# A change to a kernel

A Trainium2 kernel in raw Bass. Each change is traced through the code before it is run; then its result is given, and at the end why.

## The inputs

From the reference program:

~~~python
D_MODEL = 1024
BATCH = 1
SEQ = 1024
DEPTH = 1
GRID_W = 64
EPS = 1e-6
ATTN_HEADS = 8
ATTN_KV_HEADS = 2
ATTN_HEAD_DIM = 64
ATTN_WIDTH = ATTN_HEADS * ATTN_HEAD_DIM
KV_WIDTH = ATTN_KV_HEADS * ATTN_HEAD_DIM
Q_BLOCK = 128
ROPE_THETA = 10000.0
MLSTM_HEADS = 4
MLSTM_HEAD_DIM = 128
MLSTM_WIDTH = MLSTM_HEADS * MLSTM_HEAD_DIM
MLSTM_CHUNK = 64
CONV_WIDTH = 5
N_GATES = 4 * MLSTM_HEADS
FORGET_BIAS_LO = 3.0
FORGET_BIAS_HI = 6.0
MIX_WIDTH = ATTN_WIDTH + MLSTM_WIDTH
IN_PROJ_WIDTH = ATTN_WIDTH + 2 * KV_WIDTH + 4 * MLSTM_WIDTH + N_GATES
FFN_HIDDEN = 256 * ((8 * D_MODEL + 3 * 256 - 1) // (3 * 256))
HEAD_DIM = 64
MIX_WIDTH_2 = D_MODEL
FOX_HEADS = (MIX_WIDTH_2 // 2) // HEAD_DIM
SWA_Q_HEADS = (MIX_WIDTH_2 // 2) // HEAD_DIM
SWA_KV_HEADS = 2
SWA_GROUP = SWA_Q_HEADS // SWA_KV_HEADS
WINDOW = 128
RMS_EPS = 1e-6
FOX_W = FOX_HEADS * HEAD_DIM
SWA_W = SWA_Q_HEADS * HEAD_DIM
SWA_KV_W = SWA_KV_HEADS * HEAD_DIM
_drawn_inputs = setup_inputs
def setup_inputs(seed=0):
    out = dict(first_inputs(seed))
    for name, value in second_inputs(seed + 1).items():
        if name != "x":
            out[name + "_2"] = value
    return out
def setup_inputs(seed=0):
    import zlib
    import numpy as np
    out = dict(_drawn_inputs(seed))
    spreads = {}
    factors = {'norm_mix_g': 8.0,
     'q_norm_g': 8.0,
     'k_norm_g': 8.0,
     'conv_b': 200.0,
     'mlstm_norm_g': 33.208,
     'norm_ffn_g': 3.961,
     'final_norm_g': 8.108,
     'sinks_2': 64.0,
     'b_ada_2': 5.733,
     'g_pre_2': 3.399,
     'g_post_2': 13.622}
    for name, (base, spread) in spreads.items():
        noise = np.random.default_rng([zlib.crc32(name.encode()), seed]).standard_normal(out[name].shape)
        drawn = base * np.exp(spread * noise) if base else spread * noise
        out[name] = jnp.asarray(drawn.astype(out[name].dtype))
    for name, factor in factors.items():
        out[name] = (out[name] * factor).astype(out[name].dtype)
    return out
~~~

## The kernel

This version passes the check below. Parts that the changes do not touch are left out, as marked.

~~~python
from contextlib import ExitStack
import numpy as np
import concourse.bass as bass
from concourse import mybir
ALU = mybir.AluOpType
ACT = mybir.ActivationFunctionType
AX_X = mybir.AxisListType.X
F32 = mybir.dt.float32
F32R = mybir.dt.float32r
BF16 = mybir.dt.bfloat16
I32 = mybir.dt.int32
P = 128
D = 1024
T = 1024
HT = 512
KT = D // P
FFN = 2816
FT = FFN // P
# ... lines 19 to 37 left out
ROPE_ORDER = [4, 0, 1, 2, 3]
W_USED = [*IN1_ORDER, *range(23, 31), *range(31, 75), *range(75, 99), *range(31, 75), *range(75, 99),
          *range(99, 105), *range(99, 105), *[W_IN2_AT[x] for x in IN2_ORDER], *range(126, 134), *range(126, 134)]
N_W = len(W_USED)
AT_OUT, AT_GU, AT_DOWN, AT_HALF, AT_IN2, AT_OUT2 = 23, (31, 99), (75, 143), (167, 173), 179, 200
SMALL = {}
_at = 0
for _name, _n in (("b_ada", 48), ("b_ada_2", 24), ("norm_mix_g", 8), ("norm_ffn_g", 8),
                  ("final_norm_g", 8), ("g_pre_2", 8), ("g_post_2", 8), ("qk_g", 5), ("conv_w", 40),
                  ("conv_b", 8), ("gate_b", 1), ("mlstm_norm_g", 4), ("b_fgate", 1), ("sinks", 8),
                  ("eps", 1), ("tiny", 1), ("one", 1), ("half_pi", 1), ("inv_freq", 1), ("rope_sign", 1)):
    SMALL[_name] = (_at, _n)
    _at += _n
N_SMALL = _at
# ... lines 52 to 58 stand in the diff
    "sc p_exp val ln_r inv div "
    "sel_in g_act g_vec g_tr g_cols st_hi st_lo sel_made m_hi m_lo v_tr v_hi v_lo rows_mm rows_made masked decay "
    "s_mm wgt wgt_hi wgt_lo sums num_made den_abs den_ln den_max den_inv num_div num_sum o_sq o_mm o_ln o_r o_n o_done "
    "mix_hi mix_lo xa_in0 xa_in1 x1_made x1_kept silu gmul hid_hi hid_lo xc_in0 xc_in1 x2_made xb_kept "
    "in2_mm y2_out fsel_in pos_in swap_in z_kept ob_kept ob_in sz_in fz_in fg_act fg_vec fg_tr cols_made cum_hi cum_lo ang sines fsel_made rope2 "
    "gate2 mix2_hi mix2_lo post_made xb_in0 xb_in1 y3_out y3_n y3_add out0 out1 ").split()
class Plan:
    def __init__(self):
        self.steps, self.number, self.counts, self.total = [], {}, {}, {}
    def add(self, kind, *which):
        self.counts[(kind, *which)] = dict(self.total)
        self.total[kind] = self.total.get(kind, 0) + 1
        self.number[(kind, *which)] = self.total[kind]
        self.steps.append((kind, *which))
# ... lines 73 to 92 left out
def attention(p, jobs, fill, share, at):
# ... lines 94 to 104 left out
    for i in reversed(range(len(jobs))):
# ... lines 106 to 108 left out
        for n, u in enumerate(maxima):
            slots.setdefault(low + n * (high - low + 1) // len(maxima), []).append(("max", *jobs[i], u))
        end = low - (len(maxima) <= high - low + 1)
    for i, job in enumerate(jobs):
        at_unit.setdefault(first[i] - 2, []).append(("mrow", *job))
        if i >= 3:
            at_unit.setdefault(first[i - 2] - 1, []).append(("qhi", *job))
            at_unit.setdefault(first[i - 2], []).append(("qlo", *job))
# ... lines 117 to 129 left out
    for g, (i, u) in enumerate(units):
# ... lines 131 to 142 left out
        if u == len(units_of(*job)) - 1:
            waiting.append(("take", *job))
# ... lines 145 to 155 left out
def memory(p):
    jobs, now = {}, [0]
    def later(k, *step):
        jobs.setdefault(now[0] + k, []).append(step)
# ... lines 160 to 181 left out
    for part in range(2):
# ... lines 183 to 202 left out
        if d == 1 and h < 3 and kt in (6, 5, 4):
            do(("mhi", h + 1, 6 - kt) if kt > 4 else ("mv", h + 1))
        run_jobs()
    sums(len(M_STEPS) - 1)
    while jobs:
        run_jobs()
def norm_steps(which, n):
    return [("nr", which, n)] + [("nt", which, n, k) for k in range(KT)]
def portions(kind, out, tiles, place, paired=False):
    fill, due = [], []
    halves = [(t, n) for t in tiles for n in range(2)]
    if paired:
        halves[1:3] = halves[2:0:-1]
# ... lines 216 to 223 stand in the diff
            fill.append(steps)
    fill[-1] += due
    return fill
def in2_portions(tiles):
    return portions("proj2", "y2", tiles, lambda t: AT_IN2 + IN2_ORDER.index(t))
def first_block(p):
    fill = portions("proj", "y1", IN1_ORDER, IN1_ORDER.index, True)
    beside = {}
    def put(i, j, *steps):
        beside.setdefault(6 * i + j, []).extend(steps)
    for i, t in enumerate(IN1_ORDER):
        if t < 8:
            put(i + 1, 1, ("conv", t))
# ... lines 237 to 261 left out
    def hook(h, n, u, *steps):
        at.setdefault((("full", h, n), u), []).extend(steps)
    hook(0, 0, 1, *[x for i in sorted(beside) for x in beside[i]])
    hook(2, 0, 2, ("attend", 1))
    hook(2, 0, 4, ("khi", "full", 1))
    hook(2, 0, 6, ("klo", "full", 1))
    hook(3, 0, 2, ("vprep", "full", 1))
    hook(5, 0, 0, ("back", 0))
    for part in range(5):
        hook(6 + part // 4, part // 2 % 2, 4 * (part % 2), ("gate", part))
    p.add("tables")
    attention(p, jobs_of("full"), fill, lambda job: 0.18 if job[1] < 3 else 0.34, at)
    p.add("back", 1)
    p.add("mstart")
# ... lines 276 to 282 stand in the diff
            if n == 1 and j == 0:
                p.add("angle")
            if n == 1 and j == 2:
                p.add("sines")
    p.add("set2")
    turning = [("swap", 0), ("swap", 1)]
    for i in range(5):
        turning += [("rope2", i)] + ([("swap", i + 2)] if i < 3 else [])
    for i, t in enumerate(IN2_ORDER[:9]):
        for steps in in2_portions([t]):
            for step in steps:
                p.add(*step)
        if i == 0:
            p.add("forget")
# ... lines 297 to 309 left out
    def put(kind, h, n, u, *steps):
        at.setdefault(((kind, h, n), u), []).extend(steps)
    for h in range(8):
        before = ("fox", h - 1) if h else ("band", 6)
        put(*before, 0, 1, ("khi", "fox", h), ("klo", "fox", h))
        before = ("fox", h - 1) if h else ("band", 7)
# ... lines 316 to 326 left out
def schedule():
    p = Plan()
    p.add("start")
    p.add("w", 0)
    p.add("ada_rows")
    for step in (("xsq", 0), ("xsq", 1), ("xr", 0), ("xr", 1)):
        p.add(*step)
    for o in range(16):
        p.add("ada", o)
    p.add("mod1")
    p.add("h", 0)
    p.add("w", 1)
    p.add("h", 1)
    first_block(p)
# ... lines 341 to 354 stand in the diff
                    p.add(*extras.pop(0))
            if q % 2:
                p.add("gated", n, q // 2)
# ... lines 358 to 364 stand in the diff
        return [("fr", n)] + [("ft", n, k) for k in range(KT)] + norm_steps("pre", n)
    extras = norm_steps("ffn", 1) + 7 * [("pause",)] + [("cond",)] + [("adal", o) for o in range(48, 51)]
    for o in range(48, 72):
        extras += [("ada", o), ("adal", o + 3) if o + 3 < 72 else ("pause",)]
    gate_up(0, extras)
    down(0)
    gate_up(1, between(0))
    down(1)
    second_block(p, between(1))
    p.add("gate2", 3)
    p.add("mix2")
# ... lines 376 to 382 stand in the diff
            for _ in range(2):
                if finishing:
                    p.add(*finishing.pop(0))
        finishing += [("yr", n)] + [("yt", n, k) for k in range(KT)]
    for step in finishing:
        p.add(*step)
    p.add("end")
    return p
def pieces(q0, q1):
    return [(n, max(q0, n * HT), min(q1, (n + 1) * HT)) for n in range(2) if max(q0, n * HT) < min(q1, (n + 1) * HT)]
def span_of(d, kt):
    return (kt * P, T) if d == 0 else (0, (kt + 1) * P)
def half_of(n):
    return slice(n * HT, (n + 1) * HT)
def tile_of(k):
    return slice(k * P, (k + 1) * P)
def build(nc, a, out):
    plan = schedule()
    no, before = plan.no, plan.before
    with ExitStack() as ctx:
        s = {name: ctx.enter_context(nc.semaphore(name)) for name in SEMAPHORES}
        ps = ctx.enter_context(nc.psum_tensor("ps", [P, 8, HT], F32))
        class Area:
            def __init__(self, start_kb, end_kb):
                self.at, self.end = int(start_kb * K1), int(end_kb * K1)
            def __call__(self, name, shape, dt):
                size = int(np.prod(shape[1:])) * (2 if dt == BF16 else 4)
                t = nc.alloc_sbuf_tensor_at(name, shape, dt, offset=BASE + self.at)
                self.at += (size + 31) // 32 * 32
                assert self.at <= self.end, name
                return t
# ... lines 414 to 422 stand in the diff
        ones = fixed("ones", [P, P], F32)
        pair_ones = fixed("pair_ones", [P, P], F32)
        ident_b = fixed("ident_b", [P, P], BF16)
        band_low = fixed("band_low", [P, 2 * P], BF16)
        up_band = fixed("up_band", [P, 2 * P], BF16)
        band_keep, low_keep = band_low[:, 0:P], band_low[:, P:2 * P]
        up_keep, band_keep_t = up_band[:, 0:P], up_band[:, P:2 * P]
        mod1 = fixed("mod1", [P, 48], F32)
        mod2 = fixed("mod2", [P, 24], F32)
        s_mix = fixed("s_mix", [P, KT], F32)
        s_ffn = fixed("s_ffn", [P, KT], F32)
        s_pre = fixed("s_pre", [P, KT], F32)
        s_post = fixed("s_post", [P, KT], F32)
# ... lines 436 to 454 left out
        h_hi = area("h_hi", [P, KT, T], F32R)
        h_lo = area("h_lo", [P, KT, T], F32R)
# ... lines 457 to 470 left out
        class Buffers:
            def __init__(self, n, k_area, v_area, q_area, p_area):
                self.kk = [k_area[i](f"{n}_kk{i}", [P, T], F32R) for i in range(2)]
# ... lines 474 to 529 left out
        mix_hi = area("mix_hi", [P, KT, T], F32R)
        mix_lo = area("mix_lo", [P, KT, T], F32R)
# ... lines 532 to 537 left out
        h2_hi = [areas[n](f"h2_hi{n}", [P, KT, HT], F32R) for n in range(2)]
        h2_lo = [areas[n](f"h2_lo{n}", [P, KT, HT], F32R) for n in range(2)]
        area = Area(64, 152)
        hid_hi = area("hid_hi", [P, FT, HT], F32R)
        hid_lo = area("hid_lo", [P, FT, HT], F32R)
# ... lines 543 to 566 left out
        mix2_hi = area("mix2_hi", [P, KT, T], F32R)
        mix2_lo = area("mix2_lo", [P, KT, T], F32R)
# ... lines 569 to 585 left out
        def kept(*tiles):
            return 16 * (max(KEPT_ORDER.index(t) for t in tiles) + 1)
        def constants_set(kind, i):
            return 10 if kind != "full" else 2 * (i + 1)
        def q_src(kind, h, n):
            r = half_rows(h)
            return y[r, QA + h // 2, half_of(n)] if kind == "full" else y2[(FQ if kind == "fox" else SQ) + h // 2][r, half_of(n)]
# ... lines 593 to 600 left out
        AUX = [x for x in plan.steps if x[0] in ("vprep", "max", "mrow") or x == ("gate", 3)]
# ... lines 602 to 613 left out
        JOBS = [x[1:] for x in plan.steps if x[0] == "take"]
# ... lines 615 to 629 left out
        def columns_of(kind, h, n, u):
            c, found = 0, []
            for kt, q0, q1 in units_of(kind, h, n)[u]:
                found.append((kt, q0, q1, c if kind == "band" else q0 - n * HT))
# ... lines 634 to 649 left out
        RING = [x for x in plan.steps if x[0] in ("mv", "rows", "wgt") or (x[0] == "mout" and x[2] == 1)]
# ... lines 651 to 670 left out
        FIN = {x: i + 1 for i, x in enumerate([z[1:] for z in plan.steps if z[0] == "mfin"])}
# ... lines 672 to 674 left out
        def tensor(e):
            def three(o, slot, kw, hi, lo, start, stop):
                e.matmul(o, w_hi[slot][:, tile_of(kw)], hi, start=start, stop=False)
                e.matmul(o, w_hi[slot][:, tile_of(kw)], lo, start=False, stop=False)
                return e.matmul(o, w_lo[slot][:, tile_of(kw)], hi, start=False, stop=stop)
            def x_squares(n):
                e.wait_ge(s["const_in"], 48)
                for k in range(KT):
                    e.wait_ge(s["sq_made"], KT * n + k + 1)
                    e.matmul(ps[:, 4 + n, :], ones[:, :], sq[k % 4][:, :], start=(k == 0), stop=(k == KT - 1)).then_inc(s["acc_made"], 1)
            def ones_sum(bank, src):
                e.matmul(ps[:, bank, :], ones[:, :], src, start=True, stop=True).then_inc(s["norm_mm"], 1)
            def proj(t, n, part):
                i, chunk = IN1_ORDER.index(t), no("y1", t, n)
                bank = (chunk - 1) % 2
                if part == 0:
                    e.wait_ge(s["w_lo"], i + 1)
                    if chunk > 2:
                        e.wait_ge(s["y_out"], chunk - 2)
# ... lines 694 to 700 stand in the diff
                e.wait_ge(s["qk_sq"], r + 1)
                if r:
                    e.wait_ge(s["qk_ln"], r)
                for n in range(2):
                    x = e.matmul(ps[:, 6 + n, :], pair_ones[:, :], q_sq[r % 2][:, half_of(n)], start=True, stop=True)
                x.then_inc(s["qk_sum"], 1)
            def aux_free(step):
                if emptied := aux_emptied(step):
                    e.wait_ge(*emptied)
            def vprep(kind, i):
                bank = aux_bank("vprep", kind, i)
                aux_free(("vprep", kind, i))
                e.wait_ge(*v_ready(kind, i))
# ... lines 714 to 716 left out
            def max_unit(kind, h, n, u):
# ... lines 718 to 729 left out
                if kind == "band":
                    for i in range(2):
                        if qt + i == 0:
                            for j, keep in enumerate((band_keep, low_keep)):
                                o = ps[:, bank, j * P:(j + 1) * P]
                                e.matmul(o, q(0), A.kk[kb][:, 0:P], start=True, stop=False, skip_group_check=True)
# ... lines 736 to 738 left out
                        e.matmul(o, q(qt + i), A.kk[kb][:, (qt + i - 1) * P:(qt + i + 1) * P], start=True, stop=False, skip_group_check=True)
                        x = e.matmul(o, ident_b[:, :], band_low[:, :], start=False, stop=True, skip_group_check=True)
                else:
                    k0, k1 = half * HT, min((half + 1) * HT, T if kind == "full" else (qt + 1) * P)
                    x = e.matmul(ps[:, bank, 0:k1 - k0], q(qt), A.kk[kb][:, k0:k1], start=True, stop=(kind == "full"), skip_group_check=True)
# ... lines 744 to 758 left out
            def scores(kind, h, n, u):
# ... lines 760 to 769 left out
                for kt, q0, q1, c in columns_of(kind, h, n, u):
                    keys, q, o = tile_of(kt), slice(q0 - n * HT, q1 - n * HT), ps[:, bank, c:c + q1 - q0]
                    masked = kind == "band" or (kind == "fox" and q0 == kt * P)
                    e.matmul(o, A.kk[kb][:, keys], A.qq[b][:, q], start=True, stop=False, skip_group_check=True)
# ... lines 774 to 821 left out
            def rows(h, d, which):
                bank = ring(("rows", h, d, which))
                for n in range(2):
                    x = e.matmul(ps[:, bank + n, :], sel[:, 4 * d + h, :], (m_stack, nm_stack)[which][:, half_of(n)], start=True, stop=True)
                x.then_inc(s["rows_mm"], 1)
            def weights(h, d, kt):
# ... lines 828 to 853 left out
            def m_out(h, part):
                if part == 1:
                    bank = ring(("mout", h, 1))
                    e.wait_ge(s["o_sq"], h + 1)
                    for n in range(2):
                        x = e.matmul(ps[:, bank + n, :], ones[:, :], y[:, QM + h, half_of(n)], start=True, stop=True)
                    x.then_inc(s["o_mm"], 1)
            def mix():
                e.wait_ge(s["o_done"], 4)
            def wout(m):
                i, bank = AT_OUT + m, 2 * (m % 2)
                e.wait_ge(s["w_lo"], i + 1)
                if m >= 2:
                    e.wait_ge(s["x1_made"], 2 * (m - 1))
                for k in range(KT):
# ... lines 869 to 875 stand in the diff
                e.wait_ge(s["norm_ln"], norm_no("nr", which, n) - 1)
                ones_sum(6, acc1[n][:, :])
            def final_norm(n):
                e.wait_ge(s["acc_made"], sums_before("fr", n))
                e.wait_ge(s["norm_ln"], norm_no("fr", n) - 1)
                ones_sum(6, acc1[n][:, :])
            def gate_up(n, q):
                i, bank = AT_GU[n] + q, q % 4
                e.wait_ge(s["w_lo"], i + 1)
                if q // 2 >= 2:
                    e.wait_ge(s["gmul"], FT * n + q // 2 - 1)
                elif n == 0:
                    e.wait_ge(s["x1_made"], 16)
# ... lines 889 to 895 stand in the diff
                nk = 8 if part < 2 else FT - 16
                e.wait_ge(s["w_lo"], i + 1)
                if part == 0 and (m >= 2 or n):
                    e.wait_ge(s["x2_made"], 8 * n + m - 1)
                if m == 0:
# ... lines 901 to 907 stand in the diff
                e.wait_ge(s["w_lo"], i + 1)
                if 6 * n + j >= 2:
                    e.wait_ge(s["y2_out"], 6 * n + j - 1)
# ... lines 911 to 917 stand in the diff
                bank = (chunk - 1) % 2
                if part == 0:
# ... lines 920 to 926 stand in the diff
                e.wait_ge(s["fg_vec"], 6)
                for kt in range(KT):
                    x = e.transpose(ps[:, 7, kt * 8:(kt + 1) * 8], cum2[:, tile_of(kt)], ident[0:8, 0:8])
                x.then_inc(s["fg_tr"], 1)
            def wout2(n, j):
                i, bank = AT_OUT2 + 8 * n + j, j % 2
                e.wait_ge(s["w_lo"], i + 1)
                if 8 * n + j >= 2:
                    e.wait_ge(s["y3_out"], 8 * n + j - 1)
# ... lines 936 to 942 stand in the diff
                ones_sum(2 + n, acc3[n][:, :])
            work = {"xsq": x_squares, "proj": proj, "rsum": head_squares, "vprep": vprep, "max": max_unit,
                    "mrow": mrow, "sc": scores, "val": values, "gate": gate, "mstart": memory_start, "mv": mv, "rows": rows, "wgt": weights, "msum": m_sums,
                    "mout": m_out, "mix": mix, "wout": wout, "nr": norm, "fr": final_norm, "gu": gate_up, "down": down, "half": half,
                    "proj2": proj2, "cums": cums, "wout2": wout2, "yr": y_norm}
            for kind, *which in plan.steps:
                if kind in work:
                    work[kind](*which)
        def scalar(e):
            def copy(dst, src):
                return e.activation(dst, src, ACT.Copy)
            def exp_tables():
                e.preload_act_table_set("natural_log_exp_and_others")
            def start():
                condition(0)
                exp_tables()
            def condition(n):
                e.wait_ge(s["cond_in"], 16 * (n + 1))
# ... lines 961 to 970 stand in the diff
                    e.wait_ge(s["masks_made"], 5)
                for k in range(KT):
                    if KT * n + k >= 4:
                        e.wait_ge(s["acc_made"], KT * n + k - 3)
                    e.activation(sq[k % 4][:, :], xt[:, k, half_of(n)], ACT.Square).then_inc(s["sq_made"], 1)
            def inverse_root(r, bank, dst):
                e.wait_ge(*((s["norm_mm"], r - 2) if r > 2 else (s["acc_made"], KT * r)))
                e.activation(dst[:, :], ps[:, bank, :], ACT.Ln, bias=col("eps"), scale=1.0 / D).then_inc(s["norm_ln"], 1)
                e.wait_ge(s["norm_ln"], r)
                e.activation(dst[:, :], dst[:, :], ACT.Exp, scale=-0.5).then_inc(s["norm_r"], 1)
            def xr(n):
                inverse_root(norm_no("xr", n), 4 + n, rstd[n])
            def h(n):
                for k in range(KT):
                    e.wait_ge(s["h_pre"], KT * n + k + 1)
                    e.activation(h_hi[:, k, half_of(n)], wide[k % 4][:, :], ACT.Identity, bias=mod1[:, k:k + 1]).then_inc(s["h_hi"], 1)
            def y_out(t, n):
                e.wait_ge(s["w_mm"] if n else s["in1_mm"], IN1_ORDER.index(t) + 1)
                src = ps[:, (no("y1", t, n) - 1) % 2, :]
                if t < 8:
# ... lines 991 to 995 left out
                    copy(conv_from(t)[:, 2 + n * HT:2 + (n + 1) * HT], src).then_inc(s["y_out"], 1)
                elif OM <= t < OM + 4:
                    if n == 0:
                        e.wait_ge(s["qk_rot"], 5)
                    e.activation(y[:, t, half_of(n)], src, ACT.Sigmoid).then_inc(s["y_out"], 1)
                else:
# ... lines 1002 to 1005 left out
                    copy(y[:, t, half_of(n)], src).then_inc(s["y_out"], 1)
# ... lines 1007 to 1021 left out
            def attend(i):
                e.wait_ge(s["m_kept"], kept(QM + 1, QM + 4) if i == 0 else kept(OM, QM + 6))
                copy(A1.v[i][:, :, 64:P], ones[:, 0:64].unsqueeze(1).to_broadcast([P, KT, 64])).then_inc(s["at_set"], 1)
                copy(A1.ka[i][64:65, :].rearrange("p (a b) -> p a b", a=KT),
                     ones[64:65, :].unsqueeze(1).to_broadcast([1, KT, P])).then_inc(s["at_set"], 1)
            def k_high(kind, i):
# ... lines 1028 to 1032 left out
                copy(AB[kind].kk[i % 2][rows_of(i), :], k_src(kind, i)).then_inc(s["kk_hi"], 1)
# ... lines 1034 to 1036 left out
            def q_high(kind, h, n):
# ... lines 1038 to 1042 left out
                copy(AB[kind].qq[job % 3][rows_of(h), :], q_src(kind, h, n)).then_inc(s["q_hi"], 1)
            def mrow(kind, h, n):
# ... lines 1045 to 1049 left out
                if kind == "band":
# ... lines 1051 to 1057 left out
                    copy(sink_h[b2][64:65, :], sink_f[b2][64:65, :]).then_inc(s["sink_h"], 1)
# ... lines 1059 to 1078 left out
            def gate(part):
                gb = col("gate_b")
                if part == 0:
                    e.wait_ge(s["w_mm"], N_IN1)
# ... lines 1083 to 1091 left out
                elif part == 3:
                    for n, (dst, src) in enumerate(((m_stack, m_max), (nm_stack, n_max))):
                        e.wait_ge(s["g_vec"], 7 + n)
                        copy(dst[0:64, :], src[:, :]).then_inc(s["st_hi"], 1)
                    e.wait_ge(s["g_tr"], 1)
                    copy(a_cols[:, :, :, :], ps[:, aux_bank("gate", 3), :].rearrange("p (k d x) -> p k d x", k=KT, d=2)[:, :, :, 0:4]
                         ).then_inc(s["g_cols"], 1)
                    e.wait_ge(s["sel_in"], 16)
                    copy(sel[:, :, :].rearrange("p a b -> p (a b)"), sel_raw[:, :]).then_inc(s["sel_made"], 1)
                    copy(ones_r[:, :], ones[:, :]).then_inc(s["sel_made"], 1)
# ... lines 1102 to 1109 left out
            def m_high(h, part):
# ... lines 1111 to 1113 left out
                copy(hi[h % 2][:, :], y[:, src, :]).then_inc(s["m_hi"], 1)
            def mv(h):
                e.wait_ge(s["v_tr"], h + 1)
                head_free(h)
                copy(vh[h % 2][:, :, :].rearrange("p a b -> p (a b)"), flat(ring_bank(("mv", h)))).then_inc(s["v_hi"], 1)
            def rows(h, d, which):
# ... lines 1120 to 1123 left out
                copy((mb[d], nb)[which][:, :], flat(ring_bank(("rows", h, d, which)))).then_inc(s["rows_made"], 1)
# ... lines 1125 to 1136 left out
            def weights(h, d, kt):
                i, (q0, q1) = M_NO[(h, d, kt)], span_of(d, kt)
                e.wait_ge(s["wgt"], i + 1)
                copy(wh[i % 3][:, q0:q1], e_buf[i % 3][:, q0:q1]).then_inc(s["wgt_hi"], 1)
# ... lines 1141 to 1162 left out
            def mix():
                e.wait_ge(s["o_done"], 4)
                for k in range(KT):
                    copy(mix_hi[:, k, :], y[:, QA + k if k < 4 else QM + k - 4, :]).then_inc(s["mix_hi"], 1)
# ... lines 1167 to 1176 left out
            def normed(which, n, k):
# ... lines 1178 to 1182 left out
                copy(h2_hi[n][:, k, :], t).then_inc(s["h_hi"], 1)
# ... lines 1184 to 1192 left out
            def gated_tile(n, m):
                i, bank = AT_GU[n] + 2 * m, 2 * (m % 2)
                e.wait_ge(s["w_mm"], i + 1)
                if FT * n + m:
                    e.wait_ge(s["hid_lo"], FT * n + m)
# ... lines 1198 to 1200 left out
                e.wait_ge(s["gmul"], FT * n + m + 1)
                copy(hid_hi[:, m, :], gated[:, :]).then_inc(s["hid_hi"], 1)
            def x2_tile(n, m):
                e.wait_ge(s["x2_made"], 8 * n + m + 1)
                e.wait_ge(s["acc_made"], sums_before("x2", n, m))
                if m == 0:
                    e.wait_ge(s["hid_lo"], FT * (n + 1))
                e.activation(gated[:, :], x2[:, m, :], ACT.Square).then_inc(s["sq_made"], 1)
            def half(n, j):
                e.wait_ge(s["w_mm"], AT_HALF[n] + j + 1)
                copy(y2[SQ + j][:, half_of(n)], ps[:, j % 2, :]).then_inc(s["y2_out"], 1)
            def set2():
                e.wait_ge(s["fsel_in"], 16)
                e.wait_ge(s["xb_kept"], 32)
                e.wait_ge(s["h_lo"], 2 * KT + no("nt", "pre", 1, KT - 1))
                copy(sel_f[:, :, :].rearrange("p k c -> p (k c)"), sel_raw2[:, :]).then_inc(s["fsel_made"], 1)
            def y2_out(t, n):
                if n == 0:
                    e.wait_ge(s["in2_mm"], IN2_ORDER.index(t) + 1)
                else:
                    e.wait_ge(s["w_mm"], AT_IN2 + IN2_ORDER.index(t) + 1)
                src = ps[:, (no("y2", t, n) + 11) % 2, :]
                if t == FG:
                    e.activation(f_pre2[:, half_of(n)], src[0:8, :], ACT.Identity, bias=col("b_fgate")[0:8, :]).then_inc(s["y2_out"], 1)
# ... lines 1225 to 1229 left out
                else:
# ... lines 1231 to 1243 left out
                    copy(y2[t][:, half_of(n)], src).then_inc(s["y2_out"], 1)
# ... lines 1245 to 1252 left out
            def cums():
                e.wait_ge(s["fg_vec"], 7)
                copy(cum_split[0:8, :], f_log2[:, :]).then_inc(s["cum_hi"], 1)
                e.wait_ge(s["fg_tr"], 1)
                copy(cum_cols[:, :, :].rearrange("p a b -> p (a b)"), ps[:, 7, 0:64]).then_inc(s["cols_made"], 1)
# ... lines 1258 to 1264 left out
            def gate2(k):
                e.wait_ge(s["gate2"], no("gate2", k))
                copy(mix2_hi[:, k, :], mix2_src(k)).then_inc(s["mix2_hi"], 1)
            def mix2():
                e.wait_ge(s["post_made"], 1)
            def wout2(n, j):
                e.wait_ge(s["w_mm"], AT_OUT2 + 8 * n + j + 1)
# ... lines 1272 to 1277 left out
            work = {"start": start, "cond": lambda: condition(1), "w": round_weights, "xsq": x_squares, "xr": xr, "h": h, "y1": y_out, "silu": silu, "rtab": exp_tables,
                    "rsq": head_squares, "rln": head_roots, "attend": attend, "khi": k_high, "qhi": q_high, "mrow": mrow, "sc": scores, "take": take,
                    "gate": gate, "mstart": memory_start, "mhi": m_high, "mv": mv, "rows": rows, "decay": decay, "wgt": weights,
                    "mfin": m_finish, "minv": m_inverse, "mout": m_out, "mix": mix, "wout": wout, "nr": norm, "nt": normed,
                    "fr": final_norm, "ft": final_normed, "gated": gated_tile, "x2": x2_tile, "half": half,
                    "set2": set2, "y2": y2_out, "forget": forget, "cums": cums, "tables": exp_tables, "sines": sines, "gate2": gate2,
                    "mix2": mix2, "wout2": wout2, "yr": y_norm}
            for kind, *which in plan.steps:
                if kind in work:
                    work[kind](*which)
        def vector(e):
            def tt(dst, x, z, op):
                return e.tensor_tensor(dst, x, z, op)
            def low_part(dst, src, hi):
                return e.tensor_tensor(dst, src, hi.bitcast(F32), ALU.subtract)
            def start():
                e.memset(xp[:, :], 0.0).then_inc(s["pad_made"], 1)
# ... lines 1295 to 1301 stand in the diff
                e.wait_ge(landed, value)
                e.wait_ge(s["cond_made"], 1 + o // 48)
                if o == 0:
                    e.wait_ge(s["small_in"], 16)
                e.tensor_tensor_reduce(rows, rows, cond[o // 48][:, :], 1.0, small[:, b + i:b + i + 1], ALU.mult, ALU.add,
                                       m[:, i:i + 1]).then_inc(s["ada_done"], 1)
            def scale_col(dst, gain, m, o):
                return e.scalar_tensor_tensor(dst[:, :], m[:, o:o + KT], 1.0, cols(gain), ALU.add, ALU.mult)
            def mod_first():
                e.wait_ge(s["ada_done"], 16)
                scale_col(s_mix, "norm_mix_g", mod1, 8).then_inc(s["scale_made"], 1)
                e.memset(xp_two[1][:, 0:2], 0.0).then_inc(s["pad_made"], 1)
                e.memset(xp_two[1][:, 2 + T:4 + T], 0.0).then_inc(s["pad_made"], 1)
            def h(n):
                def low(k):
                    e.wait_ge(s["h_hi"], KT * n + k + 1)
                    e.scalar_tensor_tensor(h_lo[:, k, half_of(n)], wide[k % 4][:, :], mod1[:, k:k + 1], h_hi[:, k, half_of(n)].bitcast(F32),
                                           ALU.add, ALU.subtract).then_inc(s["h_lo"], 1)
                e.wait_ge(s["scale_made"], 1)
                e.wait_ge(s["norm_r"], n + 1)
                for k in range(KT):
                    if KT * n + k >= 4:
                        e.wait_ge(s["h_lo"], KT * n + k - 3)
                    e.scalar_tensor_tensor(wide[k % 4][:, :], xt[:, k, half_of(n)], s_mix[:, k:k + 1], rstd[n][:, :], ALU.mult,
# ... lines 1326 to 1361 left out
            def k_low(kind, i):
# ... lines 1363 to 1370 left out
                low_part(A.kk[b][rows_of(1 - i), :], k_src(kind, i), A.kk[b][rows_of(i), :]).then_inc(s["kk_lo"], 1)
# ... lines 1372 to 1379 left out
            def q_low(kind, h, n):
# ... lines 1381 to 1385 left out
                low_part(A.qa[b][0:64, :], q_src(kind, h, n), A.qq[b][rows_of(h), :]).then_inc(s["q_lo"], 1)
# ... lines 1387 to 1399 left out
            def mrow(kind, h, n):
# ... lines 1401 to 1409 left out
                if kind == "band":
                    e.wait_ge(s["sink_h"], m - 16)
                    low_part(sink_l[b2][64:65, :], sink_f[b2][64:65, :], sink_h[b2][64:65, :]).then_inc(s["sink_l"], 1)
# ... lines 1413 to 1420 left out
            def gate(part):
                if part == 0:
                    e.wait_ge(s["w_mm"], N_IN1)
# ... lines 1424 to 1436 left out
                elif part == 4:
                    for n, (dst, src) in enumerate(((m_stack, m_max), (nm_stack, n_max))):
                        e.wait_ge(s["st_hi"], n + 1)
                        low_part(dst[64:P, :], src[:, :], dst[0:64, :]).then_inc(s["st_lo"], 1)
# ... lines 1441 to 1445 left out
            def m_low(h, part):
                src, hi = ((QM + h, qh), (QM + 4 + h, kh))[part]
                e.wait_ge(s["m_hi"], no("mhi", h, part))
                low_part(y_r[:, src, :], y[:, src, :], hi[h % 2][:, :]).then_inc(s["m_lo"], 1)
            def mv(h):
                e.wait_ge(s["v_hi"], h + 1)
                low_part(y_r[:, VM + h, :], flat(ring_bank(("mv", h))), vh[h % 2][:, :, :].rearrange("p a b -> p (a b)")).then_inc(s["v_lo"], 1)
            def weights(h, d, kt):
# ... lines 1454 to 1458 left out
            def m_weights_low(h, d, kt):
                i, (q0, q1) = M_NO[(h, d, kt)], span_of(d, kt)
                e.wait_ge(s["wgt_hi"], i + 1)
                low_part(wl[i % 3][:, q0:q1], e_buf[i % 3][:, q0:q1], wh[i % 3][:, q0:q1]).then_inc(s["wgt_lo"], 1)
            def m_to(h, d, n):
                return hs[h % 2][:, half_of(n)] if d == 0 else num[:, :]
# ... lines 1465 to 1471 left out
            def m_largest(h, d, n):
                e.wait_ge(s["den_ln"], FIN[(h, d, n)])
                e.wait_ge(s["rows_made"], no("rows", h, d, 1))
                tt(den[:, :], den[:, :], nb[:, half_of(n)], ALU.max).then_inc(s["den_max"], 1)
            def m_multiply(h, d, n):
# ... lines 1477 to 1480 left out
                if d == 1:
                    e.wait_ge(s["num_div"], f)
                    tt(hs[h % 2][:, half_of(n)], hs[h % 2][:, half_of(n)], num[:, :], ALU.add).then_inc(s["num_sum"], 1)
# ... lines 1484 to 1492 left out
            def mix():
                e.wait_ge(s["o_done"], 4)
                for k in range(KT):
                    e.wait_ge(s["mix_hi"], k + 1)
                    low_part(mix_lo[:, k, :], y[:, QA + k if k < 4 else QM + k - 4, :], mix_hi[:, k, :]).then_inc(s["mix_lo"], 1)
# ... lines 1498 to 1506 left out
            def wout(m):
                bank, done = 2 * (m % 2), sums_before("wout", m)
                e.wait_ge(s["w_mm"], AT_OUT + m + 1)
                e.wait_ge(s[f"xa_in{m % 2}"], 16 * (m // 2 + 1))
                for n in range(2):
                    e.scalar_tensor_tensor(x1[:, n, m, :], ps[:, bank + n, :], mod1[:, 16 + m:17 + m], x_again[m % 2][:, half_of(n)],
                                           ALU.mult, ALU.add).then_inc(s["x1_made"], 1)
                    add_square(acc1[n], sq1[n], done + n, 2)
            def normed(which, n, k):
# ... lines 1516 to 1519 left out
                e.wait_ge(s["h_hi"], i)
                low_part(h2_lo[n][:, k, :], t, h2_hi[n][:, k, :]).then_inc(s["h_lo"], 1)
# ... lines 1522 to 1529 left out
            def gated_tile(n, m):
                i, bank = AT_GU[n] + 2 * m, 2 * (m % 2)
                e.wait_ge(s["silu"], FT * n + m + 1)
                e.wait_ge(s["w_mm"], i + 2)
                tt(gated[:, :], gated[:, :], ps[:, bank + 1, :], ALU.mult).then_inc(s["gmul"], 1)
                e.wait_ge(s["hid_hi"], FT * n + m + 1)
                if n == 0 and m == 6:
                    e.wait_ge(s["x1_kept"], 32)
                low_part(hid_lo[:, m, :], gated[:, :], hid_hi[:, m, :]).then_inc(s["hid_lo"], 1)
            def x2_tile(n, m):
# ... lines 1540 to 1545 left out
                e.wait_ge(s["w_mm"], AT_DOWN[n] + 3 * m + 3)
# ... lines 1547 to 1562 left out
            def cums():
                e.wait_ge(s["cum_hi"], 1)
                low_part(cum_split[32:40, :], f_log2[:, :], cum_split[0:8, :]).then_inc(s["cum_lo"], 1)
# ... lines 1566 to 1595 left out
            def gate2(k):
# ... lines 1597 to 1604 left out
                e.wait_ge(s["mix2_hi"], g)
                low_part(mix2_lo[:, k, :], x, mix2_hi[:, k, :]).then_inc(s["mix2_lo"], 1)
# ... lines 1607 to 1619 left out
            work = {"start": start, "w": weights_low, "ada": ada, "mod1": mod_first,
                    "h": h, "conv": conv, "rln": head_roots, "rot": rotate_heads, "vprep": vprep, "klo": k_low, "qhi": q_copy, "qlo": q_low,
                    "max": max_unit, "mrow": mrow, "div": divide, "gate": gate, "mstart": memory_start,
                    "mlo": m_low, "mv": mv, "wgt": weights, "wlo": m_weights_low, "mfin": m_finish, "mmax": m_largest,
# ... lines 1624 to 1626 left out
            for kind, *which in plan.steps:
                if kind in work:
                    work[kind](*which)
        def gpsimd(e):
# ... lines 1631 to 1640 left out
            def set3():
                e.wait_ge(s["rope2"], 15)
                e.wait_ge(s["h_lo"], 2 * KT + no("nt", "pre", 1, KT - 1))
# ... lines 1644 to 1648 left out
            def condition():
                e.wait_ge(s["h_lo"], 2 * KT + no("nt", "ffn", 1, KT - 1))
# ... lines 1651 to 1676 left out
            def keep_z(t, n):
                if t in z_tiles:
# ... lines 1679 to 1682 left out
                    e.dma_start(z_dram[z_tiles.index(t)][:, half_of(n)], stage[c % 2][:, :]).then_inc(s["z_kept"], 16)
# ... lines 1684 to 1702 left out
            for kind, *which in plan.steps:
                if kind in work:
                    work[kind](*which)
        def sync(e):
            def start():
                for n in range(2):
                    e.dma_start(xt[:, 4 * n:4 * n + 4, :], a["x"][4 * n:4 * n + 4].rearrange("k p t -> p k t")).then_inc(s["x_in"], 16)
                for n, t in enumerate((ident, ones, pair_ones)):
                    e.dma_start(t[:, :], a["consts"][n]).then_inc(s["const_in"], 16)
                e.dma_start(small[:, :], a["small"]).then_inc(s["small_in"], 16)
                e.dma_start(cmask[:, :, :], a["consts"][3:8].rearrange("n p c -> p n c")).then_inc(s["mask_in"], 16)
            def first_rows():
                for o in range(0, 16, 2):
# ... lines 1716 to 1724 stand in the diff
                e.wait_ge(s["val"], no("val", "full", last, 1, KT - 1))
                e.wait_ge(s["m_kept"], 16 * len(KEPT_ORDER))
                if part:
                    e.wait_ge(s["m_in"], 32)
                for t in (QM + 2 * part, QM + 4 + 2 * part):
                    e.dma_start(y[:, t:t + 2, :], m_dram[t:t + 2].rearrange("k p t -> p k t")).then_inc(s["m_in"], 16)
                if part:
                    e.wait_ge(s["div"], 16)
                    e.dma_start(y[:, OM:OM + 4, :], m_dram[OM:OM + 4].rearrange("k p t -> p k t")).then_inc(s["o_in"], 16)
            def gate(part):
                if part == 0:
                    e.wait_ge(s["w_mm"], N_IN1)
                    e.dma_start(sel_raw[:, :], a["sel"].rearrange("p k c -> p (k c)")).then_inc(s["sel_in"], 16)
# ... lines 1738 to 1743 left out
            def down(n, m, part):
                if part == 0:
                    if m >= 2:
                        e.wait_ge(s["x2_made"], 8 * n + m - 1)
                    elif m == 0:
                        e.wait_ge(s["x1_kept"], 32)
                        e.wait_ge(s["h_lo"], 2 * KT + no("nt", *(("pre", 0) if n else ("ffn", 1)), KT - 1))
                    e.dma_start(x1c[m % 2][:, :], x1_dram[n, m]).then_inc(s[f"xc_in{m % 2}"], 16)
            def angle():
                e.wait_ge(s["w_mm"], AT_HALF[0])
                e.dma_start(pos_i[:, :], a["positions"].to_broadcast([P, T])).then_inc(s["pos_in"], 16)
                e.wait_ge(s["h_lo"], 2 * KT + no("nt", "pre", 1, KT - 1))
# ... lines 1756 to 1764 left out
            def reload():
                e.wait_ge(s["w_mm"], AT_OUT2)
# ... lines 1767 to 1774 left out
            def wout2(n, j):
                if n == 0:
                    half, k0 = j // 4, 2 * (j % 4)
                    e.wait_ge(s["mix2_lo"], KT)
# ... lines 1779 to 1781 left out
            def y_tile(n, k):
                if k % 2:
                    e.wait_ge(s["y3_add"], 8 * n + k + 1)
                    e.dma_start(out[k - 1:k + 1, :, half_of(n)].rearrange("k p t -> p k t"), yo[:, n, k - 1:k + 1, :]).then_inc(s[f"out{n}"], 16)
# ... lines 1786 to 1791 left out
            for kind, *which in plan.steps:
# ... lines 1793 to 1808 left out
def lay_out(i):
    f = np.float32
    w_in = i["w_in"][0]
# ... lines 1812 to 1814 left out
    for n, at_row in enumerate((0, 64, 32, 96)):
        gates[:, at_row:at_row + 4] = w_in[:, o[6] + 4 * n:o[6] + 4 * n + 4]
        gate_b[at_row:at_row + 4] = i["gate_b"][0, 4 * n:4 * n + 4]
    w1 = [w_in[:, o[3]:o[4]], w_in[:, :o[3]], w_in[:, o[4]:o[6]], gates]
    w_in2 = i["w_in_2"][0]
    p = [0, 1536, 1544, 2056, 2824, 3336]
    w2 = [w_in2[:, p[3]:p[4]], w_in2[:, p[1]:p[2]], w_in2[:, p[4]:], w_in2[:, p[2]:p[3]], w_in2[:, :p[1]]]
    gu = np.stack([blocks(i["w_gate"][0]), blocks(i["w_up"][0])], 1).reshape(2 * FT, P, D)
# ... lines 1823 to 1825 left out
    weights = np.concatenate([blocks(x) for x in w1] + [blocks(i["w_out"][0]), gu, down]
# ... lines 1827 to 1871 left out
    return {"weights": weights, "ada": ada, "cond": cond, "x": x, "small": small, "consts": consts, "rope": rope,
# ... lines 1873 to 1883 left out
~~~

## The check

Each version is built for the chip and then run in the instruction-level simulator with its race detector on. The run must end, and the outputs must be finite and agree with the reference within bounds. A version can fail by a data race, a semaphore race, a deadlock, NaN or inf, wrong values, a read of memory that it has not written, or a refusal by the build. The simulator fills memory that was never written with NaN and refuses most reads of bytes that still belong to an earlier tile.

## Change 1, to the kernel above

~~~diff
--- before.py
+++ after.py
@@ -52,7 +52,7 @@
 SEMAPHORES = (
     "small_in const_in mask_in cond_in cond_made masks_made x_in "
     "ada_in0 ada_in1 ada_in2 ada_first0 ada_first1 ada_first2 ada_first3 ada_first4 ada_first5 ada_done scale_made "
-    "w_in0 w_in1 w_hi w_lo w_mm "
+    "w_in0 w_in1 w_in2 w_hi w_lo w_mm "
     "sq_made acc_made acc_zero norm_mm norm_ln norm_r x_scaled h_pre h_aff h_hi h_lo "
     "in1_mm y_out pad_made conv_taps conv_out m_kept m_in o_in rope_in qk_sq qk_sum qk_ln qk_r qk_n qk_swap qk_cos qk_sin qk_rot "
     "at_set vt aux kk_hi kk_cp kk_lo q_hi q_cp q_lo mx_mm mcol rowt row sink_f sink_h sink_l sink_mm "
@@ -216,8 +216,8 @@
     for t, n in halves:
         for part in range(3):
             steps, due = due, []
-            if part == 0 and n == (1 if paired and t == tiles[1] else 0) and not (paired and t == tiles[0]):
-                steps.append(("w", place(t) + 1))
+            if (n, part) == ((1, 0) if paired and t in tiles[:2] else (0, 1)):
+                steps.append(("w", place(t) + 2))
             steps.append((kind, t, n, part))
             if part == 2:
                 due = [(out, t, n)]
@@ -276,7 +276,7 @@
 def second_block(p, norms):
     for n in range(2):
         for j in range(6):
-            p.add("w", AT_HALF[n] + j + 1)
+            p.add("w", AT_HALF[n] + j + 2)
             p.add("half", n, j)
             for step in norms[3 * j:3 * j + 3] if n == 0 else ():
                 p.add(*step)
@@ -341,14 +341,14 @@
     memory(p)
     p.add("mix")
     for m in range(KT):
-        p.add("w", AT_OUT + m + 1)
+        p.add("w", AT_OUT + m + 2)
         p.add("wout", m)
     p.add("keep_x1")
     for step in norm_steps("ffn", 0):
         p.add(*step)
     def gate_up(n, extras):
         for q in range(2 * FT):
-            p.add("w", AT_GU[n] + q + 1)
+            p.add("w", AT_GU[n] + q + 2)
             p.add("gu", n, q)
             for _ in range(2):
                 if extras:
@@ -358,7 +358,7 @@
     def down(n):
         for m in range(KT):
             for part in range(3):
-                p.add("w", AT_DOWN[n] + 3 * m + part + 1)
+                p.add("w", AT_DOWN[n] + 3 * m + part + 2)
                 p.add("down", n, m, part)
             p.add("x2", n, m)
     def between(n):
@@ -376,7 +376,7 @@
     finishing = []
     for n in range(2):
         for j in range(KT):
-            i = AT_OUT2 + 8 * n + j + 1
+            i = AT_OUT2 + 8 * n + j + 2
             if i < N_W:
                 p.add("w", i)
             p.add("wout2", n, j)
@@ -414,9 +414,9 @@
         def flat(b0):
             return ps[:, b0:b0 + 2, :].rearrange("p a b -> p (a b)")
         wts = Area(174, 198)
-        w_raw = [wts(f"w_raw{i}", [P, KT * P], F32) for i in range(2)]
-        w_hi = [wts(f"w_hi{i}", [P, KT * P], F32R) for i in range(2)]
-        w_lo = [wts(f"w_lo{i}", [P, KT * P], F32R) for i in range(2)]
+        w_raw = [wts(f"w_raw{i}", [P, KT * P], F32) for i in range(3)]
+        w_hi = [wts(f"w_hi{i}", [P, KT * P], F32R) for i in range(3)]
+        w_lo = [Area(174 + 4 * i, 178 + 4 * i)(f"w_lo{i}", [P, KT * P], F32R) for i in range(3)]
         fixed = Area(198, 207.5)
         small = fixed("small", [P, N_SMALL], F32)
         ident = fixed("ident", [P, P], F32)
@@ -694,7 +694,7 @@
                 for k in range(3 * part, min(3 * part + 3, KT)):
                     if t == IN1_ORDER[0]:
                         e.wait_ge(s["h_lo"], KT * n + k + 1)
-                    x = three(ps[:, bank, :], i % 2, k, h_hi[:, k, half_of(n)], h_lo[:, k, half_of(n)], k == 0, k == KT - 1)
+                    x = three(ps[:, bank, :], i % 3, k, h_hi[:, k, half_of(n)], h_lo[:, k, half_of(n)], k == 0, k == KT - 1)
                 if part == 2:
                     x.then_inc(s["w_mm"] if n else s["in1_mm"], 1)
             def head_squares(r):
@@ -869,7 +869,7 @@
                     if m == 0:
                         e.wait_ge(s["mix_lo"], k + 1)
                     for n in range(2):
-                        x = three(ps[:, bank + n, :], i % 2, k, mix_hi[:, k, half_of(n)], mix_lo[:, k, half_of(n)], k == 0, k == KT - 1)
+                        x = three(ps[:, bank + n, :], i % 3, k, mix_hi[:, k, half_of(n)], mix_lo[:, k, half_of(n)], k == 0, k == KT - 1)
                 x.then_inc(s["w_mm"], 1)
             def norm(which, n):
                 e.wait_ge(s["acc_made"], sums_before("nr", which, n))
@@ -889,7 +889,7 @@
                 for k in range(KT):
                     if q == 0:
                         e.wait_ge(s["h_lo"], 2 * KT + no("nt", "ffn", n, k))
-                    x = three(ps[:, bank, :], i % 2, k, h2_hi[n][:, k, :], h2_lo[n][:, k, :], k == 0, k == KT - 1)
+                    x = three(ps[:, bank, :], i % 3, k, h2_hi[n][:, k, :], h2_lo[n][:, k, :], k == 0, k == KT - 1)
                 x.then_inc(s["w_mm"], 1)
             def down(n, m, part):
                 i, bank = AT_DOWN[n] + 3 * m + part, 4 + m % 2
@@ -901,7 +901,7 @@
                     e.wait_ge(s["hid_lo"], FT * n + 8 * part + nk)
                 for k in range(nk):
                     kk = 8 * part + k
-                    x = three(ps[:, bank, :], i % 2, k, hid_hi[:, kk, :], hid_lo[:, kk, :], kk == 0, kk == FT - 1)
+                    x = three(ps[:, bank, :], i % 3, k, hid_hi[:, kk, :], hid_lo[:, kk, :], kk == 0, kk == FT - 1)
                 x.then_inc(s["w_mm"], 1)
             def half(n, j):
                 i, bank = AT_HALF[n] + j, j % 2
@@ -911,7 +911,7 @@
                 for k in range(KT):
                     if j == 0:
                         e.wait_ge(s["h_lo"], 2 * KT + no("nt", "pre", n, k))
-                    x = three(ps[:, bank, :], i % 2, k, h2_hi[n][:, k, :], h2_lo[n][:, k, :], k == 0, k == KT - 1)
+                    x = three(ps[:, bank, :], i % 3, k, h2_hi[n][:, k, :], h2_lo[n][:, k, :], k == 0, k == KT - 1)
                 x.then_inc(s["w_mm"], 1)
             def proj2(t, n, part):
                 i, chunk = AT_IN2 + IN2_ORDER.index(t), 12 + no("y2", t, n)
@@ -920,7 +920,7 @@
                     e.wait_ge(s["w_lo"], i + 1)
                     e.wait_ge(s["y2_out"], chunk - 2)
                 for k in range(3 * part, min(3 * part + 3, KT)):
-                    x = three(ps[:, bank, :], i % 2, k, h2_hi[n][:, k, :], h2_lo[n][:, k, :], k == 0, k == KT - 1)
+                    x = three(ps[:, bank, :], i % 3, k, h2_hi[n][:, k, :], h2_lo[n][:, k, :], k == 0, k == KT - 1)
                 if part == 2:
                     x.then_inc(s["w_mm"] if n else s["in2_mm"], 1)
             def cums():
@@ -936,7 +936,7 @@
                 for k in (4, 5, 6, 7, 0, 1, 2, 3):
                     if n == 0 and j == 0:
                         e.wait_ge(s["mix2_lo"], no("gate2", k))
-                    x = three(ps[:, bank, :], i % 2, k, mix2_hi[:, k, half_of(n)], mix2_lo[:, k, half_of(n)], k == 4, k == 3)
+                    x = three(ps[:, bank, :], i % 3, k, mix2_hi[:, k, half_of(n)], mix2_lo[:, k, half_of(n)], k == 4, k == 3)
                 x.then_inc(s["w_mm"], 1)
             def y_norm(n):
                 e.wait_ge(s["acc_made"], sums_before("yr", n))
@@ -961,10 +961,8 @@
                 e.activation(cond[n][:, :], cond[n][:, :], ACT.Silu).then_inc(s["cond_made"], 1)
             def round_weights(i):
                 if i < N_W:
-                    e.wait_ge(s[f"w_in{i % 2}"], 16 * (i // 2 + 1))
-                    if i >= 2:
-                        e.wait_ge(s["w_mm"], i - 1)
-                    copy(w_hi[i % 2][:, :], w_raw[i % 2][:, :]).then_inc(s["w_hi"], 1)
+                    e.wait_ge(s[f"w_in{i % 3}"], 16 * (i // 3 + 1))
+                    copy(w_hi[i % 3][:, :], w_raw[i % 3][:, :]).then_inc(s["w_hi"], 1)
             def x_squares(n):
                 if n == 0:
                     e.wait_ge(s["x_in"], 32)
@@ -1295,7 +1293,7 @@
             def weights_low(i):
                 if i < N_W:
                     e.wait_ge(s["w_hi"], i + 1)
-                    low_part(w_lo[i % 2][:, :], w_raw[i % 2][:, :], w_hi[i % 2][:, :]).then_inc(s["w_lo"], 1)
+                    low_part(w_lo[i % 3][:, :], w_raw[i % 3][:, :], w_hi[i % 3][:, :]).then_inc(s["w_lo"], 1)
             def ada(o):
                 rows, landed, value = ada_place(o)
                 m, i, b = (mod1, o, SMALL["b_ada"][0]) if o < 48 else (mod2, o - 48, SMALL["b_ada_2"][0])
@@ -1716,9 +1714,9 @@
                     e.dma_start(ada_first[o // 2][:, :, :], a["ada"][o:o + 2].rearrange("o p d -> p o d")).then_inc(ada_place(o)[1], 16)
             def load_weights(i):
                 if i < N_W:
-                    if i >= 2:
-                        e.wait_ge(s["w_lo"], i - 1)
-                    e.dma_start(w_raw[i % 2][:, :], a["weights"][W_USED[i]]).then_inc(s[f"w_in{i % 2}"], 16)
+                    if i >= 3:
+                        e.wait_ge(s["w_mm"], i - 2)
+                    e.dma_start(w_raw[i % 3][:, :], a["weights"][W_USED[i]]).then_inc(s[f"w_in{i % 3}"], 16)
             def back(part):
                 last = 3 if part == 0 else 7
                 e.wait_ge(s["sc"], no("sc", "full", last, 1, KT - 1))
~~~

### Trace

1. The diff in order:
 - `SEMAPHORES` gains `w_in2`.
 - `portions` emits `("w", place(t) + 2)` at (n, part) = (0, 1), or at (1, 0) for the first two paired tiles.
 - `half`, `wout`, `gate_up`, `down` and `wout2` emit index +2 instead of +1.
 - `w_raw` and `w_hi` become three buffers in Area(174, 198). `w_lo[i]` sits at Area(174 + 4i, 178 + 4i).
 - Seven matmul calls use slot `i % 3`.
 - `round_weights` waits on `w_in{i % 3}` and loses its `w_mm` wait.
 - `weights_low` uses `% 3`.
 - `load_weights` waits `w_mm >= i - 2` from i = 3, in place of `w_lo >= i - 1`.

2. Space. One buffer is 1024 × 4 = 4096 bytes per partition. Three `w_raw` take 174 to 186 KB and three `w_hi` take 186 to 198 KB: 6 × 4096 = 24576 bytes, exactly the area. `w_lo[0..2]` start at 174, 178 and 182 KB, each with 4096 bytes of room. Neither assert fires, and the range equals the old six-buffer one. The semaphore list counts to about 156 names, below the 256 on the core that the Trainium skill's overview gives, of which some are reserved.

3. `w_lo[j]` has the bytes of `w_raw[j]`. Does the low part destroy its own input? `low_part(w_lo[i % 3], w_raw[i % 3], w_hi[i % 3])` has identical start, step and element size for output and first input. Each element is read before its own position is written. The Trainium skill's VectorE page reserves the two-port split that reorders halves for single-source ops, and fp32 `tensor_tensor` runs at 1×. All operands start in quadrant 0. The scalar read of `w_raw` is complete, since the vector waits `w_hi >= i + 1` and that increment sits on the copy. The matmul sees the F32R `w_lo` written by the subtract. The alias holds.

4. Can the DMA of weight i overwrite `w_lo[i % 3]` under the matmuls of i - 3? Load 3 waits `w_mm >= 1`; weight 0 adds that on its last matmul with n = 1. Load 100 waits 98, so weight 97 is finished. Load 215 waits 213, so weight 212 is finished. In `proj` only the n = 1 half increments `w_mm`. The paired order (t0,0), (t1,0), (t0,1), (t1,1) keeps the increments in weight order. Matmuls complete in program order. This write is ordered.

5. `round_weights` no longer waits for `w_mm`. Does anything protect `w_hi[i % 3]`? Its last reader is matmul i - 3. The scalar waits `w_in{i % 3} >= 16 * (i // 3 + 1)`, an increment made by load i, issued only after `w_mm >= i - 2`. For i = 5: load 5 follows `w_mm >= 3`, weight 2 is done, and the copy to `w_hi[2]` follows. For i < 3 there is no earlier reader. The chain closes through the DMA.

6. Can two loads share a semaphore in flight? Loads 1 and 4 both use `w_in1`. Load 4 waits for `w_mm >= 2`, which needs matmul 1, `w_lo >= 2`, `w_hi >= 2` and therefore the full 16 of load 1. The scalar wait for 16 is over before load 4 can increment. The same holds for 212 and 215 on `w_in2`. No semaphore race follows.

7. Does every weight get exactly one `w` step in order?
 - `schedule` gives 0 and 1. The first block gives 2 to 24 for places 0 to 22.
 - `wout` gives 25 to 32 and `gate_up(0)` 33 to 76.
 - `down(0)` gives 77 to 100, `gate_up(1)` 101 to 144 and `down(1)` 145 to 168.
 - The halves give 169 to 174 and 175 to 180.
 - Second-block places 179 to 199 give 181 to 201, and `wout2` gives 202 to 215, guarded by `i < N_W`.
 No gap or repeat. In the paired start, weight 1 exists before (t1, 0), and `w 2` arrives at (t0, 1, 0), before tile t2. The slots agree because every consumer uses the global i.

8. Can the scalar engine block itself? Step `w i` stands after matmul i - 3 in the plan. `w 3` is at (t1, 1, 0), and load 3 needs (t0, 1, 2), emitted just before. `w 4` is at (t2, 0, 1), and load 4 needs t1's second half, earlier. `w 25` stands before `wout 0`, and load 25 needs weight 22, also earlier. Scalar and vector only await earlier plan work.

9. The sync queue is the delicate place, since a load blocks the DMAs behind it. The loop that dispatches `load_weights` is in omitted lines, so its prefetch distance is not visible. Three distances can be tested at `w 24`, emitted with tile 22:
 - Distance 0: load 24 waits 22, earlier work.
 - Distance 1: load 25 waits `w_mm >= 23`, the end of the first projection, which sync `gate(0)` also awaits.
 - Distance 2: load 26 waits 24, the first `wout` tile. That tile needs `mix`, which needs the memory phase and its `sel_in` and `m_in` from sync DMAs later in the plan. That would be a cycle.
 The printed order gives a hint. `("w", 0)` stands before `ada_rows`. With distance 2 the old code would have held the row loads until `w_lo >= 1`, an odd choice; distance 1 puts load 1 there with no wait. Distance 1 fits better, but no printed line proves it.

10. With distance 1, the load issued beside matmul p waits for matmul p itself. In `down(0)` at m = 2, part 0, load 84 waits 82, the end of weight 81. That matmul waits `x2_made >= 1`, needing the `x1c` tile of m = 0, sent before. The load of m = 2 follows and is needed only by its `x2` step. At the last second-block tile, load 202 waits 200, the same threshold as `reload`. `gate_up` extras place `adal` three rows ahead of its `ada`. No cycle is visible.

11. Did other code lean on the removed scalar wait? Formerly `w i` beside matmul i - 1 proved that i - 2 was complete. Now `w i` beside i - 2 proves that i - 3 is. At a given plan position the proof is about the same matmul, at most one part later in the projections. No printed reader relies on that one part.

12. Forecast: the riskiest new access is the DMA into `w_raw[i % 3]` over a live `w_lo`, closed by `e.wait_ge(s["w_mm"], i - 2)`. The remaining doubt is a deadlock through the unseen prefetch distance at weight 26. The printed lines favour a pass.

Verdict before the run: it passes the check (chance of passing: 77 in 100).

### Result

The version passed the check. It also gave the right result on a Trainium2 chip.

## Why change 1 passed

A near version read memory that it had not written, or went out of bounds:

~~~text
RuntimeError: Attempt to read data for sbuf tensor w_hi2_54 (id: 11) accessed memory that's uninitialized
~~~

From that version to this one:

~~~diff
--- before.py
+++ after.py
@@ -217,5 +217,5 @@
         for part in range(3):
             steps, due = due, []
-            if part == (0 if paired and t == tiles[1] else 1) and n == (1 if paired and t == tiles[1] else 0) and not (paired and t == tiles[0]):
+            if (n, part) == ((1, 0) if paired and t in tiles[:2] else (0, 1)):
                 steps.append(("w", place(t) + 2))
             steps.append((kind, t, n, part))
~~~

Three slots hold because each weight gets one `w` step, in order. The engines identify weights by counts, so a skipped index shifts the later counts of `w_hi` and `w_lo`. The paired start is the irregular place. Its halves run (t0,0), (t1,0), (t0,1), (t1,1), and `(n, part) == ((1, 0) if paired and t in tiles[:2] else (0, 1))` emits `w 2` at t0's second half and `w 3` at t1's.

The near version's `not (paired and t == tiles[0])` gave t0 no step. The plan went 0, 1, 3, 4, and nothing wrote `w_hi[2]` before tile 2. Its message names `w_hi2`, though no reader. The likely reader is the first matmul of tile 2. Rounding 3 and 4 raises `w_hi` to 4, the low part of weight 3 then raises `w_lo` to 3, and tile 2 passes `e.wait_ge(s["w_lo"], i + 1)`, whose count does not say which weight it counts.

Reuse is kept by `e.wait_ge(s["w_mm"], i - 2)` before the DMA. It covers the matmuls that read both `w_hi[i % 3]` and the `w_lo` lying on `w_raw[i % 3]`. The scalar copy inherits that order through `w_in{i % 3}`. The rule is from the code. The pass on the chip agrees.

The trace in hindsight. Step 7 decided it: it ran the new condition and placed `w 2` at (t0, 1, 0), the very step that the near version lacks, though it did not say what a gap would read. Steps 4 and 5 closed the other real risk, reuse of the three slots. Recounted: 156 semaphore names, 24576 bytes, `w` steps 0 to 215, load 84 waiting for 82. Step 9 rested on left-out dispatch lines and guessed a prefetch distance of 1; the pass settles that no deadlock occurs, but not which distance is used. The near version speaks against that guess: if each load hung on the `w` step one index earlier, the missing `w 2` would also have dropped load 3, the scalar engine would have stalled at `w 3`, and tile 2 would not have passed its `w_lo` wait. The likely reader named above therefore fits distance 0, though the dispatch lines are not printed. Steps 8, 10 and 11 also lean on unprinted waits and dispatch order, and the pass settles their deadlock doubts for this schedule.

To carry over. When buffer depth and prefetch position change in a plan whose waits are plain counts, list the emitted indices through any irregular start and confirm that each appears once and in order, then check that the load waits for the last reader of every buffer sharing its bytes.
